# A change to a kernel

A Trainium2 kernel in raw Bass. Each change is traced through the code before it is run; then its result is given, and at the end why.

## The inputs

From the reference program:

~~~python
D_MODEL = 1024
BATCH = 1
SEQ = 256
DEPTH = 2
HEAD_DIM = 64
ATT_WIDTH = D_MODEL // 2
ATT_HEADS = ATT_WIDTH // HEAD_DIM
SG_WIDTH = D_MODEL // 4
SG_GROUPS = 4
SG_GROUP_DIM = SG_WIDTH // SG_GROUPS
CONV_WIDTH = D_MODEL // 4
MIX_WIDTH = ATT_WIDTH + SG_WIDTH + CONV_WIDTH
Q_OFF = 0
K_OFF = Q_OFF + ATT_WIDTH
V_OFF = K_OFF + ATT_WIDTH
SGU_OFF = V_OFF + ATT_WIDTH
SGV_OFF = SGU_OFF + SG_WIDTH
CA_OFF = SGV_OFF + SG_WIDTH
CG_OFF = CA_OFF + CONV_WIDTH
IN_COLS = CG_OFF + CONV_WIDTH
MOBA_BLOCK = 256
MOBA_TOPK = 3
Q_CHUNK = 128
SG_CHUNK = 128
CONV_TAPS = 31
ROPE_THETA = 10000.0
N_EXPERTS = 16
N_EXPERT_GROUPS = 4
EXPERTS_PER_GROUP = N_EXPERTS // N_EXPERT_GROUPS
TOP_K = 2
D_EXPERT = D_MODEL // 2
LN_EPS = 1e-5
NEG = -1e30
DEEPNORM_ALPHA = (2.0 * DEPTH) ** 0.25
DEEPNORM_BETA = (8.0 * DEPTH) ** -0.25
kernel_name = "hymba_moba_gmlp_conformer_grouped_moe"
_drawn_inputs = setup_inputs
def setup_inputs(seed: int = 0) -> dict:
    key = jax.random.key(seed)
    ks = jax.random.split(key, 24)
    f32 = jnp.float32
    nrm = lambda k, shape, sc: jax.random.normal(k, shape, f32) * sc
    gain = lambda k, shape: 1.0 + 0.02 * jax.random.normal(k, shape, f32)
    return {
        "x": jax.random.normal(ks[0], (BATCH, SEQ, D_MODEL), f32),
        "ln_in_g": gain(ks[1], (D_MODEL,)),
        "ln_in_b": nrm(ks[2], (D_MODEL,), 0.02),
        "w_in": nrm(ks[3], (DEPTH, D_MODEL, IN_COLS), D_MODEL ** -0.5),
        "w_out": nrm(ks[4], (DEPTH, MIX_WIDTH, D_MODEL), MIX_WIDTH ** -0.5 * DEEPNORM_BETA),
        "sg_ln_g": gain(ks[5], (DEPTH, SG_WIDTH)),
        "sg_ln_b": nrm(ks[6], (DEPTH, SG_WIDTH), 0.02),
        "sg_w": nrm(ks[7], (DEPTH, SG_GROUPS, SG_CHUNK, SG_CHUNK), SG_CHUNK ** -0.5),
        "sg_b": gain(ks[8], (DEPTH, SG_GROUPS, SG_CHUNK)),
        "conv_w": nrm(ks[9], (DEPTH, CONV_TAPS, CONV_WIDTH), CONV_TAPS ** -0.5),
        "conv_b": nrm(ks[10], (DEPTH, CONV_WIDTH), 0.02),
        "conv_ln_g": gain(ks[11], (DEPTH, CONV_WIDTH)),
        "conv_ln_b": nrm(ks[12], (DEPTH, CONV_WIDTH), 0.02),
        "ln_mix_g": gain(ks[13], (DEPTH, D_MODEL)),
        "ln_mix_b": nrm(ks[14], (DEPTH, D_MODEL), 0.02),
        "w_router": nrm(ks[15], (D_MODEL, N_EXPERTS), D_MODEL ** -0.5),
        "router_bias": nrm(ks[16], (N_EXPERTS,), 0.01),
        "w_gate": nrm(ks[17], (DEPTH, N_EXPERTS, D_MODEL, D_EXPERT), D_MODEL ** -0.5),
        "w_up": nrm(ks[18], (DEPTH, N_EXPERTS, D_MODEL, D_EXPERT), D_MODEL ** -0.5),
        "w_down": nrm(ks[19], (DEPTH, N_EXPERTS, D_EXPERT, D_MODEL), D_EXPERT ** -0.5 * DEEPNORM_BETA),
        "ln_ffn_g": gain(ks[20], (DEPTH, D_MODEL)),
        "ln_ffn_b": nrm(ks[21], (DEPTH, D_MODEL), 0.02),
    }
def setup_inputs(seed=0):
    import zlib
    import numpy as np
    out = dict(_drawn_inputs(seed))
    spreads = {}
    factors = {'sg_ln_g': 14.596,
     'sg_ln_b': 17.202,
     'sg_b': 4.627,
     'conv_b': 3.012,
     'conv_ln_g': 4.413,
     'conv_ln_b': 8.0}
    for name, (base, spread) in spreads.items():
        noise = np.random.default_rng([zlib.crc32(name.encode()), seed]).standard_normal(out[name].shape)
        drawn = base * np.exp(spread * noise) if base else spread * noise
        out[name] = __import__('jax').numpy.asarray(drawn.astype(out[name].dtype))
    for name, factor in factors.items():
        out[name] = (out[name] * factor).astype(out[name].dtype)
    return out
~~~

## The kernel

This version passes the check below. Parts that the changes do not touch are left out, as marked.

~~~python
import math
from contextlib import ExitStack
import numpy as np
import concourse.bass as bass
from concourse import mybir
ALU = mybir.AluOpType
ACT = mybir.ActivationFunctionType
AX_X = mybir.AxisListType.X
F32 = mybir.dt.float32
BF16 = mybir.dt.bfloat16
I32 = mybir.dt.int32
P = 128
SEQ = 256
TB = SEQ // P
D = 1024
KC = D // P
DEPTH = 2
HD = 64
# ... lines 19 to 26 left out
EXPERTS = 16
EGROUPS = 4
PER_GROUP = EXPERTS // EGROUPS
DE = 512
FC = DE // P
PAIRS = EXPERTS // 2
# ... lines 33 to 36 left out
ALPHA = (2.0 * DEPTH) ** 0.25
SCALE = HD ** -0.5
BANK = 512
UNIT = 4096
RING = 8
SLABS = 5 + 2
PAIR_UNITS = 6
LAYER_UNITS = SLABS + PAIR_UNITS * PAIRS
SLAB_COLS = [2048, 0, 512, 1536, 1024]
BODY = 4
# ... lines 47 to 56 stand in the diff
    inv = (10000.0 ** (-np.arange(half, dtype=np.float64) / half)).astype(np.float32)
    ang = np.arange(SEQ, dtype=np.float32)[:, None] * inv[None, :]
    for b in range(TB):
        t[:, T_COS + b * half:T_COS + (b + 1) * half] = np.cos(ang[b * P:(b + 1) * P].astype(np.float64))
        t[:, T_SIN + b * half:T_SIN + (b + 1) * half] = np.sin(ang[b * P:(b + 1) * P].astype(np.float64))
    t[:, T_IOTA:T_IOTA + SLOTS] = np.arange(SLOTS)
# ... lines 63 to 69 stand in the diff
def trunk(nc, x, ln_in_g, ln_in_b, w_in, w_out, sg_ln_g, sg_ln_b, sg_w, sg_b, conv_w, conv_b,
          conv_ln_g, conv_ln_b, ln_mix_g, ln_mix_b, w_router, router_bias, w_gate, w_up, w_down,
          ln_ffn_g, ln_ffn_b, table, out):
    with ExitStack() as ctx:
        def sb(name, shape, dt=F32):
            return ctx.enter_context(nc.sbuf_tensor(name, [P] + shape, dt))
        def sem(name):
            return ctx.enter_context(nc.semaphore(name))
        bank = [ctx.enter_context(nc.psum_tensor(f"bank{i}", [P, BANK], F32)) for i in range(8)]
        ring = sb("ring", [RING, UNIT])
# ... lines 80 to 85 stand in the diff
        uv = sb("uv", [TB, 2 * SG])
        v_rows = mix[:, :, 0:ATT]
# ... lines 88 to 99 stand in the diff
        ones_bf = sb("ones_bf", [P], BF16)
        ident_bf = sb("ident_bf", [P], BF16)
        mask_bf = sb("mask_bf", [2 * P], BF16)
        half_neg = sb("half_neg", [1])
        stats = sb("stats", [TB, 2, 6])
        mv = sb("mv", [TB, 2])
        n_ln = TB + DEPTH * LN_TILES
        var_eps = sb("var_eps", [n_ln])
        rstd = sb("rstd", [n_ln])
# ... lines 109 to 123 left out
        by_cos = [area_b[:, i * 1024:i * 1024 + 512] for i in range(2)]
        by_sin = [area_b[:, i * 1024 + 512:i * 1024 + 1024] for i in range(2)]
        qkT = area_b[:, 0:2048].rearrange("p (i c t) -> p i c t", i=2, c=HEADS // 2)
        probT = area_b[:, :].rearrange("p (g n) -> p g n", g=6)
        xe = area_a[:, 0:1024].rearrange("p (c s) -> p c s", c=KC)
        silu = area_a[:, 1024:1536]
        hid = area_a[:, 1536:2048]
        hidT = area_a[:, 2048:2560].rearrange("p (c s) -> p c s", c=FC)
        y = area_b[:, 0:1024]
# ... lines 133 to 139 stand in the diff
        orders = area_b[:, 0:3 * P]
        cmp = area_b[:, 2048:2048 + 2 * TB * EXPERTS * PER_GROUP].rearrange("p (i n) -> p i n", i=2)
# ... lines 142 to 148 stand in the diff
        table_in = sem("table_in")
# ... lines 150 to 155 stand in the diff
        casts = sem("casts")
        pool_const = sem("pool_const")
# ... lines 158 to 170 stand in the diff
        glu_ready = sem("glu_ready")
        convT_pe = sem("convT_pe")
# ... lines 173 to 186 left out
        probT_pe = sem("probT_pe")
        probT_ready = sem("probT_ready")
# ... lines 189 to 196 stand in the diff
        before_pe = sem("before_pe")
        routed = sem("routed")
        acc_init = sem("acc_init")
        dve_step = sem("dve_step")
        class Pass:
            def __init__(self, name, used_sem, landed_sems, unit0, used0, pair0, rounds):
# ... lines 203 to 207 left out
                self.used = used_sem
# ... lines 209 to 214 left out
        for l in range(DEPTH):
# ... lines 216 to 221 left out
            passes.append((m, o))
# ... lines 223 to 226 left out
        def bcast_row(ap1d, n):
            return ap1d.rearrange("(a n) -> a n", a=1).to_broadcast([P, n])
        block = ctx.enter_context(nc.Block())
        @block.sync
        def _(sp):
# ... lines 232 to 239 stand in the diff
                sp.dma_start(sgb_rows, sg_b.rearrange("l g t -> (l g) t")).then_inc(setup_in, 16)
# ... lines 241 to 248 stand in the diff
                        sp.dma_start(dst[:, :, i, :],
                                     src.rearrange("(a l) n -> a l n", a=1).to_broadcast([P, DEPTH, SG]))\
                          .then_inc(small_in, 16)
            def load_slab(l, i, n):
                if n >= RING:
                    sp.wait_ge(used, n - RING + 1)
                dst = unit_at(n).rearrange("p (c n) -> p c n", c=KC)
                if i < 5:
                    src = w_in[l].rearrange("(p c) n -> p c n", c=KC)[:, :, SLAB_COLS[i]:SLAB_COLS[i] + BANK]
                else:
                    src = w_out[l].rearrange("(p c) n -> p c n", c=KC)[:, :, (i - 5) * BANK:(i - 4) * BANK]
                sp.dma_start(dst, src).then_inc(landed[n % RING], 16)
            def load_pairs(l, ps, rnd, it):
                for j in range(BODY):
                    first = it * (2 * BODY) + 2 * j
                    for u in range(PAIR_UNITS):
                        k = PAIR_UNITS * j + u
                        turn = rnd * (ITERS * BODY * PAIR_UNITS) + it * (BODY * PAIR_UNITS)
                        sp.wait_ge(ps.used, turn + (ps.used0 + k - RING + 1))
                        half = u // 2 if u < 4 else u - 4
# ... lines 269 to 272 left out
                        src = w[:, bass.ds(first, 2), half * 2048:(half + 1) * 2048]
# ... lines 274 to 276 left out
            for l in range(DEPTH):
# ... lines 278 to 284 left out
                with sp.Fori(0, ITERS) as it:
                    load_pairs(l, main, 0, it)
                sp.wait_ge(routed, l + 1)
                n = sp.value_load(fullest[0:1, l:l + 1], min_val=0, max_val=SEQ)
                with sp.If(n > SLOTS):
                    sp.wait_ge(used, (l + 1) * LAYER_UNITS)
                    sp.sem_inc(more.used, RING)
                    with sp.Fori(0, ROUNDS - 1) as rnd:
                        with sp.Fori(0, ITERS) as it:
# ... lines 294 to 300 stand in the diff
        def _(pe):
            pe.wait_ge(table_in, 16)
            def setup():
                pe.wait_ge(setup_in, 16 * 4)
                pe.wait_ge(sgw_masked, 1)
                nt = DEPTH * TAPS + DEPTH
                for cb in range(CB):
                    pe.transpose(bank[3][:, cb * nt:(cb + 1) * nt], taps_rows[:, cb * P:(cb + 1) * P],
                                 ident[0:nt, 0:nt])
                pe.transpose(bank[3][:, 256:256 + DEPTH * GROUPS], sgb_rows,
                             ident[0:DEPTH * GROUPS, 0:DEPTH * GROUPS]).then_inc(setup_pe, 1)
                for n in range(DEPTH * GROUPS):
# ... lines 313 to 327 stand in the diff
                for c in range(KC):
                    mm = pe.matmul(dst[:, :], xT[:, c, b * P:(b + 1) * P], w[:, c, :],
                                   start=c == 0, stop=c == KC - 1)
                if b == TB - 1:
                    mm.then_inc(used, 1)
# ... lines 333 to 336 left out
            def experts(l, ps, rnd, it):
                s = ps.s
                pairs_before = rnd * PAIRS + it * BODY
                def nth(name, j, k=1, per=1):
                    pe.wait_ge(s[name], pairs_before * per + ((ps.pair0 + j) * per + k))
# ... lines 342 to 346 left out
                def gather(j):
                    nth("pick", j, 1, 2)
                    for c in range(KC):
                        for b in range(TB):
                            mm = pe.matmul(bank[c // 4][:, (c % 4) * P:(c % 4 + 1) * P], h[:, b, c::KC],
                                           pick[:, b, :], start=b == 0, stop=b == TB - 1)
                        if c % 4 == 3:
                            mm.then_inc(s["gathered"], 1)
                    nth("pick", j, 2, 2)
                    if j >= 2:
                        nth("added", j - 2, 3, 4)
                    elif j == 1:
                        nth("back", 0)
                    for b in range(TB):
# ... lines 361 to 368 stand in the diff
                                k = 4 * (u // 2) + c
                                mm = pe.matmul(bank[2 + u % 2][e * SLOTS:(e + 1) * SLOTS, :],
                                               xe[:, k, e * SLOTS:(e + 1) * SLOTS], w[:, e, c, :],
                                               start=k == 0, stop=k == KC - 1)
# ... lines 373 to 382 stand in the diff
                    for u in range(2):
                        w = landed_unit(PAIR_UNITS * j + 4 + u).rearrange("p (e c n) -> p e c n", e=2, c=2)
                        for n in range(2):
                            for c in range(2):
                                for e in range(2):
                                    k = 2 * u + c
                                    mm = pe.matmul(bank[5 + n][e * SLOTS:(e + 1) * SLOTS, :],
                                                   hidT[:, k, e * SLOTS:(e + 1) * SLOTS],
                                                   w[:, e, c, n * BANK:(n + 1) * BANK],
                                                   start=k == 0, stop=k == FC - 1)
                        mm.then_inc(ps.used, 1)
                def combine(j):
                    nth("y", j, 2, 2)
# ... lines 396 to 401 stand in the diff
                                       y[:, n * BANK:(n + 1) * BANK], start=True, stop=True)
                        mm.then_inc(s["comb"], 1)
                gather(0)
                for j in range(BODY):
# ... lines 406 to 423 stand in the diff
                    for c in range(KC):
                        mm = pe.matmul(bank[4 + k // 2][:, (k % 2) * SEQ:(k % 2 + 1) * SEQ],
                                       w[:, c, k * P:(k + 1) * P], xT[:, c, :], start=c == 0, stop=c == KC - 1)
                mm.then_inc(used, 1)
# ... lines 428 to 510 left out
                                       v_rows[:, kb, hd * HD:(hd + 1) * HD], start=kb == 0, stop=kb == 1)
                mm.then_inc(pv_pe, 1)
# ... lines 513 to 538 stand in the diff
                pe.matmul(bank[5][:, 0:16], before_bf[:, :], mask_row[:, 0, :], start=True, stop=True)
                pe.matmul(bank[5][:, 16:32], ones_bf[:, :], mask_row[:, 0, :], start=True, stop=False)
                pe.matmul(bank[5][:, 16:32], before_bf[:, :], mask_row[:, 1, :], start=False, stop=True)
                pe.matmul(bank[5][:, 32:48], ones_bf[:, :], mask_row[:, 0, :], start=True, stop=False)
# ... lines 543 to 548 stand in the diff
                n = pe.value_load(fullest[0:1, l:l + 1], min_val=0, max_val=SEQ)
                with pe.If(n > SLOTS):
                    with pe.Fori(0, ROUNDS - 1) as rnd:
                        with pe.Fori(0, ITERS) as it:
# ... lines 553 to 562 stand in the diff
                    act.activation(xT[:, 0:4, b * P:(b + 1) * P],
                                   bank[2 * b][:, :].rearrange("p (c t) -> p c t", c=4), ACT.Copy).then_inc(tr_act, 1)
            def experts(l, ps, rnd, it):
                s = ps.s
                pairs_before = rnd * PAIRS + it * BODY
                units_before = pairs_before * PAIR_UNITS
                def nth(name, j, k=1, per=1):
                    act.wait_ge(s[name], pairs_before * per + ((ps.pair0 + j) * per + k))
                def tokens(j):
                    for half in range(2):
                        nth("gathered", j, half + 1, 2)
                        act.activation(xe[:, 4 * half:4 * half + 4, :],
                                       bank[half][:, :].rearrange("p (c s) -> p c s", c=4), ACT.Copy)\
                           .then_inc(s["xe"], 1)
                    nth("pick_t", j)
                    act.activation(back[j % 2], bank[7][:, 0:SEQ].rearrange("p (b t) -> p b t", b=TB), ACT.Copy)\
                       .then_inc(s["back"], 1)
                tokens(0)
                for j in range(BODY):
                    act.wait_ge(ps.used, units_before + (ps.used0 + PAIR_UNITS * j + 4))
                    act.activation(silu, bank[2][:, :], ACT.Silu).then_inc(s["silu"], 1)
                    if j < BODY - 1:
                        tokens(j + 1)
                    act.wait_ge(ps.used, units_before + (ps.used0 + PAIR_UNITS * (j + 1)))
# ... lines 587 to 598 stand in the diff
                for b in range(TB):
                    act.activation(uv[:, b, :], bank[6 + b][:, :], ACT.Gelu_apprx_tanh).then_inc(gelu_ready, 1)
                for b in range(TB):
                    act.wait_ge(qkT_pe, 4 * l + 2 * b + 1)
                    act.activation(qkT[:, 0, :, b * P:(b + 1) * P],
                                   bank[b][:, :].rearrange("p (c t) -> p c t", c=4), ACT.Copy).then_inc(qkT_act, 1)
                act.wait_ge(v0_pe, l + 1)
                act.activation(v_rows[:, 0, :], bank[4][:, :], ACT.Copy).then_inc(v_ready, 1)
                for qb in range(TB):
                    act.wait_ge(max_ready, TB * l + qb + 1)
                    for hd in range(HEADS):
                        if qb == 0:
                            src, dst = bank[6 + hd % 2][:, (hd // 2) * P:(hd // 2 + 1) * P], prob0[:, hd, :]
                        else:
                            src = bank[2 * (hd // 4) + hd % 2][:, (hd // 2 % 2) * SEQ:(hd // 2 % 2 + 1) * SEQ]
                            dst = prob1[:, hd, :]
                        act.activation(dst, src, ACT.Exp, bias=neg_max[:, qb, hd:hd + 1], scale=SCALE,
                                       accum_out=row_sum[:, qb, hd:hd + 1]).then_inc(exp_done, 1)
# ... lines 617 to 629 stand in the diff
                act.wait_ge(routed, l + 1)
                n = act.value_load(fullest[0:1, l:l + 1], min_val=0, max_val=SEQ)
# ... lines 632 to 636 left out
        def _(pool):
            norms = [0]
            def inverse_deviations(n):
                for _ in range(n):
                    i = norms[0]
                    norms[0] += 1
                    pool.wait_ge(ln_var, i + 1)
                    pool.tensor_tensor(rstd[:, i:i + 1], var_eps[:, i:i + 1], half_neg[:, :], ALU.pow)\
                        .then_inc(ln_rstd, 1)
# ... lines 646 to 657 stand in the diff
                    a = by_cos[b].rearrange("p (h x d) -> p h x d", h=HEADS, x=2)
                    s = by_sin[b].rearrange("p (h x d) -> p h x d", h=HEADS, x=2)
                    o = qk_rows[:, b, i * ATT:(i + 1) * ATT].rearrange("p (h x d) -> p h x d", h=HEADS, x=2)
# ... lines 661 to 672 stand in the diff
        @block.vector
        def _(dve):
            steps = [0]
            def step(ins):
                steps[0] += 1
                ins.then_inc(dve_step, 1)
# ... lines 679 to 691 stand in the diff
            def norm_apply(i, src, dst, b, gain, shift, signal):
                step(dve.scalar_tensor_tensor(out=dst, in0=src, scalar=mv[:, b, 0:1], in1=gain,
                                              op0=ALU.subtract, op1=ALU.mult))
# ... lines 695 to 706 stand in the diff
                    dve.tensor_copy(xT[:, 4:8, b * P:(b + 1) * P],
                                    bank[2 * b + 1][:, :].rearrange("p (c t) -> p c t", c=4)).then_inc(tr_dve, 1)
            def rotary_products(l, i):
                for b in range(TB):
                    src = bank[2 * i + b][:, :].rearrange("p (h d) -> p h d", d=HD // 2)
                    if i == 1:
                        dve.wait_ge(rot_done, 2 * TB * l + b + 1)
                    for t0, dst in ((T_COS, by_cos[b]), (T_SIN, by_sin[b])):
                        angle = tab[:, t0 + b * 32:t0 + (b + 1) * 32].unsqueeze(1).to_broadcast([P, 16, 32])
                        ins = dve.tensor_tensor(dst.rearrange("p (h d) -> p h d", d=HD // 2), src, angle, ALU.mult)
                    ins.then_inc(rot_products, 1)
            def routing(l):
# ... lines 719 to 756 left out
                for b in range(TB):
                    ins = dve.scalar_tensor_tensor(out=numbered[:, b, :], in0=bank[5][:, b * 16:(b + 1) * 16], scalar=1.0,
# ... lines 759 to 766 left out
            def experts(l, ps, rnd, it):
# ... lines 768 to 770 left out
                def nth(name, j, k=1, per=1):
                    dve.wait_ge(s[name], pairs_before * per + ((ps.pair0 + j) * per + k))
# ... lines 773 to 788 left out
                def add_back(j):
                    for k in range(4):
                        b, n = k // 2, k % 2
                        nth("comb", j, k + 1, 4)
                        a = acc[:, b, n * BANK:(n + 1) * BANK]
                        dve.tensor_tensor(a, a, bank[(7, 4)[k % 2]][:, :], ALU.add).then_inc(s["added"], 1)
                picks(0)
                for j in range(BODY):
                    if j < BODY - 1:
                        picks(j + 1)
                    nth("silu", j)
                    dve.tensor_tensor(hid, silu, bank[3][:, :], ALU.mult).then_inc(s["hid"], 1)
# ... lines 801 to 814 stand in the diff
                    dve.tensor_copy(tapsT[:, :, :], bank[3][:, 0:CB * nt].rearrange("p (c k) -> p c k", c=CB))
                    dve.tensor_copy(sgbT[:, :], bank[3][:, 256:256 + DEPTH * GROUPS])
                    for n in range(DEPTH):
# ... lines 818 to 828 stand in the diff
                        tap = tapsT[:, cb, l * TAPS + k:l * TAPS + k + 1]
                        src = glu[:, cb, k:k + SEQ]
                        if k == 0:
                            ins = dve.tensor_scalar(conv[:, cb, :], src, tap,
                                                    tapsT[:, cb, DEPTH * TAPS + l:DEPTH * TAPS + l + 1], ALU.mult, ALU.add)
                        else:
                            dve.wait_ge(conv_step, CB * TAPS * l + n - 1)
                            ins = dve.scalar_tensor_tensor(out=conv[:, cb, :], in0=src, scalar=tap,
                                                           in1=conv[:, cb, :], op0=ALU.mult, op1=ALU.add)
                        ins.then_inc(conv_step, 1)
                if l == 0:
                    dve.wait_ge(small_in, 16 * 7)
                    dve.tensor_copy(before_bf[:, :], orders[:, 0:P]).then_inc(casts, 1)
                    dve.tensor_copy(ident_bf[:, :], ident).then_inc(casts, 1)
                    dve.tensor_copy(mask_bf[:, :], orders[:, P:3 * P]).then_inc(casts, 1)
                    dve.wait_ge(casts, 3)
                dve.wait_ge(used, l * LAYER_UNITS + 2)
                rotary_products(l, 0)
                dve.wait_ge(used, l * LAYER_UNITS + 3)
# ... lines 848 to 858 left out
                for qb in range(TB):
                    for i in range((2, 4)[qb]):
                        dve.wait_ge(scores_pe, 6 * l + 2 * qb + i + 1)
                        if qb == 0:
                            src = bank[6 + i][:, :].rearrange("p (h k) -> p h k", h=4)
                            dst = row_max[:, 0, i::2]
                        else:
                            src = bank[i][:, :].rearrange("p (h k) -> p h k", h=2)
                            dst = row_max[:, 1, 4 * (i // 2) + i % 2:4 * (i // 2) + i % 2 + 3:2]
                        ins = dve.tensor_reduce(dst, src, AX_X, ALU.max)
                    step(ins)
                    dve.tensor_scalar(neg_max[:, qb, :], row_max[:, qb, :], -SCALE, None, ALU.mult).then_inc(max_ready, 1)
                dve.wait_ge(spatial_pe, l + 1)
                for b in range(TB):
                    for g in range(GROUPS):
                        ins = dve.scalar_tensor_tensor(
# ... lines 875 to 878 left out
                ins.then_inc(sg_out, 1)
# ... lines 880 to 882 left out
                step(dve.reciprocal(row_inv[:, :, :], row_sum[:, :, :]))
                dve.wait_ge(pv_pe, TB * (l + 1))
                for qb in range(TB):
                    dve.tensor_tensor(mix[:, qb, 0:ATT].rearrange("p (h d) -> p h d", h=HEADS),
                                      bank[4 + qb][:, :].rearrange("p (h d) -> p h d", h=HEADS),
# ... lines 888 to 906 stand in the diff
                with dve.Fori(0, ITERS) as it:
                    experts(l, main, 0, it)
                n = dve.value_load(fullest[0:1, l:l + 1], min_val=0, max_val=SEQ)
                with dve.If(n > SLOTS):
                    with dve.Fori(0, ROUNDS - 1) as rnd:
                        dve.tensor_scalar(slot[:, :, :, :], slot[:, :, :, :], -float(SLOTS), None, ALU.add)\
# ... lines 913 to 920 stand in the diff
def kernel(**inputs):
# ... lines 922 to 925 left out
    for name in _ORDER:
        a = np.ascontiguousarray(inputs[name])
        arrays[f"in_{name}"] = a
        args.append(nc.dram_tensor(f"in_{name}", a.shape, mybir.dt.from_np(a.dtype), kind="ExternalInput").ap())
    arrays["in_table"] = constants()
    args.append(nc.dram_tensor("in_table", (P, T_COLS), F32, kind="ExternalInput").ap())
    args.append(nc.dram_tensor("out_0", (1, SEQ, D), F32, kind="ExternalOutput").ap())
# ... lines 933 to 935 left out
~~~

## The check

Each version is built for the chip and then run in the instruction-level simulator with its race detector on. The run must end, and the outputs must be finite and agree with the reference within bounds. A version can fail by a data race, a semaphore race, a deadlock, NaN or inf, wrong values, a read of memory that it has not written, or a refusal by the build. The simulator fills memory that was never written with NaN and refuses most reads of bytes that still belong to an earlier tile.

## Change 1, to the kernel above

~~~diff
--- before.py
+++ after.py
@@ -47,10 +47,10 @@
 TURNS = BODY * PAIR_UNITS // RING
 ITERS = PAIRS // BODY
 assert BODY * PAIR_UNITS % RING == 0
-T_COS, T_SIN, T_IOTA, T_TIE, T_FOLD, T_ID, T_BEFORE, T_MASK = 0, 64, 128, 192, 208, 224, 352, 480
+T_COS, T_SIN, T_IOTA, T_TIE, T_ID, T_BEFORE, T_MASK = 0, 64, 128, 192, 208, 336, 464
 T_COLS = T_MASK + 256
 LN_TILES = 4 * TB
-ZERO_COLS = 512
+COL_NORMS = 2 * DEPTH
 def constants():
     t = np.zeros((P, T_COLS), np.float32)
     half = HD // 2
@@ -63,7 +63,6 @@
     t[:, T_TIE:T_TIE + 16] = (np.arange(4)[None, :] < np.arange(4)[:, None]).reshape(-1)
     r = np.arange(P)
     t[:, T_ID:T_ID + P] = r[:, None] == r[None, :]
-    t[:, T_FOLD:T_FOLD + EXPERTS] = r[:, None] % 32 == np.arange(EXPERTS)[None, :]
     t[:, T_BEFORE:T_BEFORE + P] = r[:, None] < r[None, :]
     t[:, T_MASK + P:T_MASK + 2 * P] = np.where(r[None, :] > r[:, None], np.float32(NEG), np.float32(0))
     return t
@@ -80,6 +79,7 @@
         h = sb("h", [TB, D])
         xT = sb("xT", [KC, SEQ])
         mix = sb("mix", [TB, D])
+        normal = mix
         acc = mix
         area_a = sb("area_a", [3072])
         area_b = sb("area_b", [3072])
@@ -88,12 +88,13 @@
         glu = sb("glu", [CB, PAD + SEQ])
         conv = mix[:, 0, 0:CB * SEQ].rearrange("p (c t) -> p c t", c=CB)
         ln_par = sb("ln_par", [2, D])
+        col_par = sb("col_par", [COL_NORMS, 2, KC])
         sg_ln = sb("sg_ln", [DEPTH, 2, SG])
         cv_ln = sb("cv_ln", [DEPTH, 2, CV])
         sgwT = sb("sgwT", [DEPTH, GROUPS, P])
         sgbT = sb("sgbT", [DEPTH * GROUPS])
         tapsT = sb("tapsT", [CB, DEPTH * TAPS + DEPTH])
-        w_rt = sb("w_rt", [KC, 32])
+        w_rt = sb("w_rt", [KC, EXPERTS])
         r_bias = sb("r_bias", [EXPERTS])
         tab = sb("tab", [T_BEFORE])
         before_bf = sb("before_bf", [P], BF16)
@@ -133,7 +134,6 @@
         back = [area_b[:, 1024 + 256 * i:1280 + 256 * i].rearrange("p (b t) -> p b t", b=TB) for i in range(2)]
         pick = area_b[:, 1536:1792].rearrange("p (b s) -> p b s", b=TB)
         pick_w = area_b[:, 1792:2048].rearrange("p (b s) -> p b s", b=TB)
-        parts = area_b[:, 0:SEQ]
         sgw_rows = area_a[:, 0:1024].rearrange("p (n s) -> p n s", n=DEPTH * GROUPS)
         taps_rows = area_a[0:DEPTH * TAPS + DEPTH, 1024:1280]
         sgb_rows = area_a[0:DEPTH * GROUPS, 1280:1408]
@@ -142,7 +142,6 @@
         rt_e, score, biased, rank, sel = (
             area_b[:, 2304 + 32 * i:2336 + 32 * i].rearrange("p (b e) -> p b e", b=TB) for i in range(5))
         ident = tab[:, T_ID:T_ID + P]
-        fold = tab[:, T_FOLD:T_FOLD + EXPERTS]
         iota = tab[:, T_IOTA:T_IOTA + SLOTS]
         tie = tab[:, T_TIE:T_TIE + 16].rearrange("p (i j) -> p i j", i=4)
         x_in = sem("x_in")
@@ -150,6 +149,7 @@
         setup_in = sem("setup_in")
         small_in = sem("small_in")
         par_in = sem("par_in")
+        col_par_in = sem("col_par_in")
         out_done = sem("out_done")
         landed = [sem(f"landed{i}") for i in range(RING)]
         used = sem("used")
@@ -158,13 +158,16 @@
         sgw_masked = sem("sgw_masked")
         setup_pe = sem("setup_pe")
         setup_copied = sem("setup_copied")
+        norm_ready = sem("norm_ready")
         h_ready = sem("h_ready")
+        result_ready = sem("result_ready")
         ln_var = sem("ln_var")
         ln_rstd = sem("ln_rstd")
         tr_pe = sem("tr_pe")
         tr_act = sem("tr_act")
         tr_dve = sem("tr_dve")
         sig_ready = sem("sig_ready")
+        gain_step = sem("gain_step")
         gelu_ready = sem("gelu_ready")
         sgv_ready = sem("sgv_ready")
         conv_step = sem("conv_step")
@@ -189,8 +192,6 @@
         pv_pe = sem("pv_pe")
         att_out = sem("att_out")
         proj_pe = sem("proj_pe")
-        parts_pe = sem("parts_pe")
-        parts_copied = sem("parts_copied")
         router_pe = sem("router_pe")
         router_exp = sem("router_exp")
         mask_ready = sem("mask_ready")
@@ -232,8 +233,11 @@
             for b in range(TB):
                 sp.dma_start(h[:, b, :], x[0, b * P:(b + 1) * P, :]).then_inc(x_in, 16)
             sp.dma_start(tab[:, :], table[:, 0:T_BEFORE]).then_inc(table_in, 16)
-            sp.dma_start(ln_par[:, 0, :], bcast_row(ln_in_g, D)).then_inc(par_in, 16)
-            sp.dma_start(ln_par[:, 1, :], bcast_row(ln_in_b, D)).then_inc(par_in, 16)
+            for i, (src_in, src_mix, src_ffn) in enumerate(((ln_in_g, ln_mix_g, ln_ffn_g), (ln_in_b, ln_mix_b, ln_ffn_b))):
+                sp.dma_start(col_par[:, 0, i, :], src_in.rearrange("(p c) -> p c", c=KC)).then_inc(col_par_in, 16)
+                sp.dma_start(col_par[:, 1::2, i, :], src_mix.rearrange("l (p c) -> p l c", c=KC)).then_inc(col_par_in, 16)
+                sp.dma_start(col_par[:, 2::2, i, :], src_ffn[0:DEPTH - 1].rearrange("l (p c) -> p l c", c=KC))\
+                  .then_inc(col_par_in, 16)
             def load_setup():
                 sp.dma_start(taps_rows[0:DEPTH * TAPS, :], conv_w.rearrange("l k c -> (l k) c")).then_inc(setup_in, 16)
                 sp.dma_start(taps_rows[DEPTH * TAPS:, :], conv_b).then_inc(setup_in, 16)
@@ -241,8 +245,9 @@
                 sp.dma_start(sgw_rows, sg_w.rearrange("l g t s -> t (l g) s")).then_inc(setup_in, 16)
             def load_small():
                 sp.dma_start(orders, table[:, T_BEFORE:T_COLS]).then_inc(small_in, 16)
-                sp.wait_ge(pool_const, 4)
-                sp.dma_start(w_rt[:, :, 0:EXPERTS], w_router.rearrange("(p c) n -> p c n", c=KC)).then_inc(small_in, 16)
+                sp.dma_start(ln_par[:, 0, :], bcast_row(ln_in_g, D)).then_inc(par_in, 16)
+                sp.dma_start(ln_par[:, 1, :], bcast_row(ln_in_b, D)).then_inc(par_in, 16)
+                sp.dma_start(w_rt[:, :, :], w_router.rearrange("(p c) n -> p c n", c=KC)).then_inc(small_in, 16)
                 sp.dma_start(r_bias[:, :], bcast_row(router_bias, EXPERTS)).then_inc(small_in, 16)
                 for dst, g, s in ((sg_ln, sg_ln_g, sg_ln_b), (cv_ln, conv_ln_g, conv_ln_b)):
                     for i, src in enumerate((g, s)):
@@ -294,7 +299,7 @@
                             load_pairs(l, more, rnd, it)
                     sp.wait_ge(more.used, RING + (ROUNDS - 1) * PAIRS * PAIR_UNITS)
             for b in range(TB):
-                sp.wait_ge(h_ready, 2 * TB * DEPTH + b + 1)
+                sp.wait_ge(result_ready, b + 1)
                 sp.dma_start(out[0, b * P:(b + 1) * P, :], h[:, b, :]).then_inc(out_done, 16)
             sp.wait_ge(out_done, 16 * TB)
         @block.tensor
@@ -313,15 +318,15 @@
                     mm = pe.transpose(bank[6 + n // 4][:, (n % 4) * P:(n % 4 + 1) * P], sgw_rows[:, n, :], ident)
                     if n % 4 == 3:
                         mm.then_inc(setup_pe, 1)
-            def turn(src, b, stage):
+            def turn(src, b):
                 for half in range(2):
                     dst = bank[2 * b + half]
                     for c in range(4):
                         mm = pe.transpose(dst[:, c * P:(c + 1) * P], src[:, b, 4 * half + c::KC], ident)
                     mm.then_inc(tr_pe, 1)
-            def wait_xT(stage):
-                pe.wait_ge(tr_act, 2 * (stage + 1))
-                pe.wait_ge(tr_dve, 2 * (stage + 1))
+            def wait_xT(stage, b):
+                pe.wait_ge(tr_act, TB * stage + b + 1)
+                pe.wait_ge(tr_dve, TB * stage + b + 1)
             def block_slab(n, b, dst):
                 wait_unit(pe, n)
                 w = unit_at(n).rearrange("p (c n) -> p c n", c=KC)
@@ -361,8 +366,9 @@
                         mm = pe.transpose(bank[7][:, b * P:(b + 1) * P], pick_w[:, b, :], ident)
                     mm.then_inc(s["pick_t"], 1)
                 def gate_up(j):
-                    nth("xe", j, 2, 2)
                     for u in range(4):
+                        if u % 2 == 0:
+                            nth("xe", j, u // 2 + 1, 2)
                         w = landed_unit(PAIR_UNITS * j + u).rearrange("p (e c n) -> p e c n", e=2, c=4)
                         for c in range(4):
                             for e in range(2):
@@ -373,10 +379,8 @@
                         mm.then_inc(ps.used, 1)
                 def turn_hid(j):
                     nth("hid", j)
-                    if j >= 1:
-                        nth("added", j - 1, 4, 4)
                     for c in range(FC):
-                        mm = pe.transpose(bank[4][:, c * P:(c + 1) * P], hid[:, c::FC], ident)
+                        mm = pe.transpose(bank[2][:, c * P:(c + 1) * P], hid[:, c::FC], ident)
                     mm.then_inc(s["hid_t"], 1)
                 def down(j):
                     nth("hidT", j)
@@ -396,6 +400,8 @@
                     nth("back", min(j + 1, BODY - 1))
                     for k in range(4):
                         b, n = k // 2, k % 2
+                        if k == 1 and j:
+                            nth("added", j - 1, 4, 4)
                         if k >= 2:
                             nth("added", j, k - 1, 4)
                         mm = pe.matmul(bank[(7, 4)[k % 2]][:, :], back[j % 2][:, b, :],
@@ -406,18 +412,20 @@
                     gate_up(j)
                     if j:
                         combine(j - 1)
-                    if j < BODY - 1:
+                    elif j < BODY - 1:
                         gather(j + 1)
                     turn_hid(j)
+                    if j and j < BODY - 1:
+                        gather(j + 1)
                     down(j)
                 combine(BODY - 1)
                 nth("added", BODY - 1, 4, 4)
             for l in range(DEPTH):
                 u0 = l * LAYER_UNITS
                 for b in range(TB):
-                    pe.wait_ge(h_ready, 2 * TB * l + b + 1)
-                    turn(h, b, 3 * l)
-                wait_xT(3 * l)
+                    pe.wait_ge(norm_ready, 2 * TB * l + b + 1)
+                    turn(normal, b)
+                wait_xT(3 * l, TB - 1)
                 wait_unit(pe, u0)
                 w = unit_at(u0).rearrange("p (c n) -> p c n", c=KC)
                 for k in (2, 3, 0, 1):
@@ -513,26 +521,22 @@
                 pe.wait_ge(conv_out, l + 1)
                 for b in range(TB):
                     pe.wait_ge(att_out, TB * l + b + 1)
-                    turn(mix, b, 3 * l + 1)
-                wait_xT(3 * l + 1)
-                for b in range(TB):
+                    turn(mix, b)
+                for b in range(TB):
+                    wait_xT(3 * l + 1, b)
                     for n in range(2):
                         mm = block_slab(u0 + 5 + n, b, bank[4 + 2 * b + n])
-                    if b == 0:
-                        mm.then_inc(proj_pe, 1)
-                for b in range(TB):
-                    pe.wait_ge(h_ready, 2 * TB * l + TB + b + 1)
-                    turn(h, b, 3 * l + 2)
-                wait_xT(3 * l + 2)
-                for c in range(KC):
-                    g = slice(32 * (c % 4), 32 * (c % 4 + 1))
-                    mm = pe.matmul(bank[6][g, 0:SEQ], w_rt[:, c, :], xT[:, c, :], start=c < 4, stop=c >= 4,
-                                   tile_position=(0, 32 * (c % 4)))
-                mm.then_inc(parts_pe, 1)
-                pe.wait_ge(parts_copied, l + 1)
-                for b in range(TB):
-                    mm = pe.matmul(bank[4][:, b * EXPERTS:(b + 1) * EXPERTS], parts[:, b * P:(b + 1) * P], fold,
-                                   start=True, stop=True)
+                        if b == 0:
+                            mm.then_inc(proj_pe, 1)
+                for b in range(TB):
+                    pe.wait_ge(norm_ready, 2 * TB * l + TB + b + 1)
+                    turn(normal, b)
+                    wait_xT(3 * l + 2, b)
+                    if l == 0 and b == 0:
+                        pe.wait_ge(small_in, 16 * 7)
+                    for c in range(KC):
+                        mm = pe.matmul(bank[4][:, b * EXPERTS:(b + 1) * EXPERTS], xT[:, c, b * P:(b + 1) * P],
+                                       w_rt[:, c, :], start=c == 0, stop=c == KC - 1)
                 mm.then_inc(router_pe, 1)
                 pe.wait_ge(mask_ready, l + 1)
                 pe.wait_ge(casts, 3)
@@ -543,6 +547,7 @@
                 pe.matmul(bank[5][:, 32:48], ones_bf[:, :], mask_row[:, 1, :], start=False, stop=True)\
                   .then_inc(before_pe, 1)
                 main, more = passes[l]
+                pe.wait_ge(h_ready, 2 * TB * (l + 1))
                 with pe.Fori(0, ITERS) as it:
                     experts(l, main, 0, it)
                 pe.wait_ge(routed, l + 1)
@@ -553,10 +558,17 @@
                             experts(l, more, rnd, it)
         @block.scalar
         def _(act):
-            def next_params(n, gain, shift, free_after):
+            def next_params(gain, shift, free_after):
                 act.wait_ge(h_ready, free_after)
                 act.dma_start(ln_par[:, 0, :], bcast_row(gain, D)).then_inc(par_in, 16)
                 act.dma_start(ln_par[:, 1, :], bcast_row(shift, D)).then_inc(par_in, 16)
+            def scaled_columns(stage, norm):
+                for b in range(TB):
+                    act.wait_ge(tr_pe, 4 * stage + 2 * b + 1)
+                    for c in range(4):
+                        ins = act.activation(xT[:, c, b * P:(b + 1) * P], bank[2 * b][:, c * P:(c + 1) * P], ACT.Identity,
+                                             scale=col_par[:, norm, 0, c:c + 1], bias=col_par[:, norm, 1, c:c + 1])
+                    ins.then_inc(tr_act, 1)
             def copy_columns(stage):
                 for b in range(TB):
                     act.wait_ge(tr_pe, 4 * stage + 2 * b + 1)
@@ -587,12 +599,13 @@
                     for n in range(2):
                         act.activation(y[:, n * BANK:(n + 1) * BANK], bank[5 + n][:, :], ACT.Copy)\
                            .then_inc(s["y"], 1)
+            act.wait_ge(col_par_in, 16 * 6)
             for l in range(DEPTH):
-                next_params(2 * l + 1, ln_mix_g[l], ln_mix_b[l], 2 * TB * l + TB)
-                copy_columns(3 * l)
+                scaled_columns(3 * l, 2 * l)
                 act.wait_ge(used, l * LAYER_UNITS + 1)
                 act.activation(conv_sig, bank[5][:, :].rearrange("p (c t) -> p c t", c=CB), ACT.Sigmoid)\
                    .then_inc(sig_ready, 1)
+                next_params(ln_mix_g[l], ln_mix_b[l], 2 * TB * l + TB)
                 act.wait_ge(conv_ln_done, TB * (l + 1))
                 act.activation(mix[:, :, ATT + SG:D], mix[:, :, ATT + SG:D], ACT.Silu).then_inc(conv_out, 1)
                 act.wait_ge(used, l * LAYER_UNITS + 4)
@@ -617,13 +630,11 @@
                 act.wait_ge(used, l * LAYER_UNITS + 5)
                 act.activation(v_rows[:, 1, :], bank[5][:, :], ACT.Copy).then_inc(v_ready, 1)
                 copy_columns(3 * l + 1)
-                copy_columns(3 * l + 2)
-                next_params(2 * l + 2, ln_ffn_g[l], ln_ffn_b[l], 2 * TB * l + 2 * TB)
-                act.wait_ge(parts_pe, l + 1)
-                act.activation(parts, bank[6][:, 0:SEQ], ACT.Copy).then_inc(parts_copied, 1)
+                scaled_columns(3 * l + 2, 2 * l + 1)
                 act.wait_ge(router_pe, l + 1)
                 act.activation(rt_e[:, :, :], bank[4][:, 0:TB * EXPERTS].rearrange("p (b e) -> p b e", b=TB),
                                ACT.Exp, scale=-1.0).then_inc(router_exp, 1)
+                next_params(ln_ffn_g[l], ln_ffn_b[l], 2 * TB * l + 2 * TB)
                 main, more = passes[l]
                 with act.Fori(0, ITERS) as it:
                     experts(l, main, 0, it)
@@ -646,12 +657,19 @@
             pool.memset(half_neg[:, :], -0.5).then_inc(pool_const, 1)
             pool.memset(ones_bf[:, :], 1.0).then_inc(pool_const, 1)
             pool.memset(glu[:, :, 0:PAD], 0.0).then_inc(pool_const, 1)
-            pool.memset(w_rt[:, :, :], 0.0).then_inc(pool_const, 1)
-            pool.wait_ge(pool_const, 4)
+            pool.wait_ge(pool_const, 3)
             inverse_deviations(TB)
             pool.wait_ge(setup_in, 16 * 4)
             pool.affine_select(out=sgw_rows, in_=sgw_rows, compare_op=ALU.is_ge, fill=0.0, base=0,
                                pattern=[[0, DEPTH * GROUPS], [-1, P]], channel_multiplier=1).then_inc(sgw_masked, 1)
+            products = [0]
+            def gain_and_shift(b, first):
+                pool.wait_ge(norm_ready, first + b + 1)
+                pool.wait_ge(par_in, 32 * (first // TB + 1))
+                pool.tensor_tensor(h[:, b, :], normal[:, b, :], ln_par[:, 0, :], ALU.mult).then_inc(gain_step, 1)
+                products[0] += 1
+                pool.wait_ge(gain_step, products[0])
+                pool.tensor_tensor(h[:, b, :], h[:, b, :], ln_par[:, 1, :], ALU.add).then_inc(h_ready, 1)
             def rotate(l, i):
                 for b in range(TB):
                     pool.wait_ge(rot_products, 2 * TB * l + 2 * i + b + 1)
@@ -661,12 +679,17 @@
                     pool.tensor_tensor(o[:, :, 0, :], a[:, :, 0, :], s[:, :, 1, :], ALU.subtract)
                     pool.tensor_tensor(o[:, :, 1, :], a[:, :, 1, :], s[:, :, 0, :], ALU.add).then_inc(rot_done, 1)
             for l in range(DEPTH):
+                for b in range(TB):
+                    gain_and_shift(b, 2 * TB * l)
                 rotate(l, 0)
                 rotate(l, 1)
                 inverse_deviations(TB)
                 inverse_deviations(TB)
-                inverse_deviations(TB)
-                for b in range(TB):
+                for b in range(TB):
+                    inverse_deviations(1)
+                    gain_and_shift(b, 2 * TB * l + TB)
+                for b in range(TB):
+                    pool.wait_ge(tr_pe, 4 * (3 * l + 2) + 2 * b + 2)
                     pool.wait_ge(h_ready, 2 * TB * l + TB + b + 1)
                     pool.tensor_scalar(acc[:, b, :], h[:, b, :], ALPHA, 1.0, ALU.mult, ALU.mult).then_inc(acc_init, 1)
                 inverse_deviations(TB)
@@ -679,13 +702,15 @@
                 dve.wait_ge(dve_step, steps[0])
             norms = [0]
             def norm_stats(src, b, width):
-                i = norms[0]
-                norms[0] += 1
                 parts = max(1, width // BANK)
                 w = width // parts
                 for k in range(parts):
                     ins = dve.bn_stats(stats[:, b, k, :], src[:, k * w:(k + 1) * w])
                 step(ins)
+                return norm_variance(b, parts)
+            def norm_variance(b, parts):
+                i = norms[0]
+                norms[0] += 1
                 step(dve.bn_aggr(mv[:, b, :], stats[:, b, 0:parts, :]))
                 dve.tensor_scalar(var_eps[:, i:i + 1], mv[:, b, 1:2], EPS, None, ALU.add).then_inc(ln_var, 1)
                 return i
@@ -695,12 +720,22 @@
                 dve.wait_ge(ln_rstd, i + 1)
                 dve.scalar_tensor_tensor(out=dst, in0=dst, scalar=rstd[:, i:i + 1], in1=shift,
                                          op0=ALU.mult, op1=ALU.add).then_inc(signal, 1)
-            def layer_norm(src, dst, b, gain, shift, width, signal):
-                norm_apply(norm_stats(src, b, width), src, dst, b, gain, shift, signal)
+            def norm_center(i, src, b):
+                dve.wait_ge(ln_rstd, i + 1)
+                dve.tensor_scalar(normal[:, b, :], src, mv[:, b, 0:1], rstd[:, i:i + 1], ALU.subtract, ALU.mult)\
+                   .then_inc(norm_ready, 1)
             def layer_norms(src, dst, gain, shift, width, signal):
                 i = [norm_stats(src(b), b, width) for b in range(TB)]
                 for b in range(TB):
                     norm_apply(i[b], src(b), dst(b), b, gain, shift, signal)
+            def scaled_columns(stage, norm):
+                for b in range(TB):
+                    dve.wait_ge(tr_pe, 4 * stage + 2 * b + 2)
+                    for c in range(4):
+                        ins = dve.tensor_scalar(xT[:, 4 + c, b * P:(b + 1) * P], bank[2 * b + 1][:, c * P:(c + 1) * P],
+                                                col_par[:, norm, 0, 4 + c:5 + c], col_par[:, norm, 1, 4 + c:5 + c],
+                                                ALU.mult, ALU.add)
+                    ins.then_inc(tr_dve, 1)
             def copy_columns(stage):
                 for b in range(TB):
                     dve.wait_ge(tr_pe, 4 * stage + 2 * b + 2)
@@ -801,14 +836,18 @@
                     if j:
                         add_back(j - 1)
                     nth("hid_t", j)
-                    dve.tensor_copy(hidT, bank[4][:, :].rearrange("p (c s) -> p c s", c=FC)).then_inc(s["hidT"], 1)
+                    dve.tensor_copy(hidT, bank[2][:, :].rearrange("p (c s) -> p c s", c=FC)).then_inc(s["hidT"], 1)
                 add_back(BODY - 1)
                 nth("added", BODY - 1, 4, 4)
-            dve.wait_ge(x_in, 16 * TB)
-            dve.wait_ge(par_in, 32)
-            layer_norms(lambda b: h[:, b, :], lambda b: h[:, b, :], ln_par[:, 0, :], ln_par[:, 1, :], D, h_ready)
+            x_norm = []
+            for b in range(TB):
+                dve.wait_ge(x_in, 16 * (b + 1))
+                x_norm.append(norm_stats(h[:, b, :], b, D))
+            for b in range(TB):
+                norm_center(x_norm[b], h[:, b, :], b)
+            dve.wait_ge(col_par_in, 16 * 6)
             for l in range(DEPTH):
-                copy_columns(3 * l)
+                scaled_columns(3 * l, 2 * l)
                 if l == 0:
                     dve.wait_ge(setup_pe, DEPTH + 1)
                     nt = DEPTH * TAPS + DEPTH
@@ -818,11 +857,12 @@
                         ins = dve.tensor_copy(sgwT[:, n, :, :], bank[6 + n][:, :].rearrange("p (g t) -> p g t", g=GROUPS))
                     ins.then_inc(setup_copied, 1)
                     dve.wait_ge(setup_copied, 1)
-                    dve.wait_ge(pool_const, 4)
+                    dve.wait_ge(pool_const, 3)
                 dve.wait_ge(sig_ready, l + 1)
                 dve.tensor_tensor(glu[:, :, PAD:PAD + SEQ], bank[4][:, :].rearrange("p (c t) -> p c t", c=CB),
                                   conv_sig, ALU.mult).then_inc(glu_ready, 1)
                 dve.wait_ge(glu_ready, l + 1)
+                dve.wait_ge(h_ready, 2 * TB * l + TB)
                 for k in range(TAPS):
                     for cb in range(CB):
                         n = CB * k + cb
@@ -888,19 +928,19 @@
                                       row_inv[:, qb, :].unsqueeze(2).to_broadcast([P, HEADS, HD]), ALU.mult)\
                        .then_inc(att_out, 1)
                 copy_columns(3 * l + 1)
-                dve.wait_ge(par_in, 32 * (2 * l + 2))
-                for b in range(TB):
-                    if b == 0:
-                        dve.wait_ge(proj_pe, l + 1)
-                    else:
-                        dve.wait_ge(used, l * LAYER_UNITS + 7)
+                for b in range(TB):
                     for n in range(2):
-                        ins = dve.scalar_tensor_tensor(out=h[:, b, n * BANK:(n + 1) * BANK],
-                                                       in0=h[:, b, n * BANK:(n + 1) * BANK], scalar=ALPHA,
-                                                       in1=bank[4 + 2 * b + n][:, :], op0=ALU.mult, op1=ALU.add)
+                        if b == 0:
+                            dve.wait_ge(proj_pe, 2 * l + n + 1)
+                        else:
+                            dve.wait_ge(used, l * LAYER_UNITS + 6 + n)
+                        half = h[:, b, n * BANK:(n + 1) * BANK]
+                        step(dve.scalar_tensor_tensor(out=half, in0=half, scalar=ALPHA,
+                                                      in1=bank[4 + 2 * b + n][:, :], op0=ALU.mult, op1=ALU.add))
+                        ins = dve.bn_stats(stats[:, b, n, :], half)
                     step(ins)
-                    layer_norm(h[:, b, :], h[:, b, :], b, ln_par[:, 0, :], ln_par[:, 1, :], D, h_ready)
-                copy_columns(3 * l + 2)
+                    norm_center(norm_variance(b, 2), h[:, b, :], b)
+                scaled_columns(3 * l + 2, 2 * l + 1)
                 routing(l)
                 dve.wait_ge(acc_init, TB * (l + 1))
                 main, more = passes[l]
@@ -913,8 +953,14 @@
                            .then_inc(more.s["renumber"], 1)
                         with dve.Fori(0, ITERS) as it:
                             experts(l, more, rnd, it)
-                dve.wait_ge(par_in, 32 * (2 * l + 3))
-                layer_norms(lambda b: acc[:, b, :], lambda b: h[:, b, :], ln_par[:, 0, :], ln_par[:, 1, :], D, h_ready)
+                if l < DEPTH - 1:
+                    norm = [norm_stats(acc[:, b, :], b, D) for b in range(TB)]
+                    for b in range(TB):
+                        norm_center(norm[b], acc[:, b, :], b)
+                else:
+                    dve.wait_ge(par_in, 32 * (2 * l + 3))
+                    layer_norms(lambda b: acc[:, b, :], lambda b: h[:, b, :], ln_par[:, 0, :], ln_par[:, 1, :], D,
+                                result_ready)
 _ORDER = ["x", "ln_in_g", "ln_in_b", "w_in", "w_out", "sg_ln_g", "sg_ln_b", "sg_w", "sg_b", "conv_w", "conv_b",
           "conv_ln_g", "conv_ln_b", "ln_mix_g", "ln_mix_b", "w_router", "router_bias", "w_gate", "w_up", "w_down",
           "ln_ffn_g", "ln_ffn_b"]
~~~

### Trace

1. Hunks in order.
- Constants: `T_FOLD` goes, `T_ID, T_BEFORE, T_MASK` become 208, 336, 464; `COL_NORMS` = 4; the fold fill goes.
- Buffers: `normal = mix` (also `acc`), new `col_par`, `w_rt` narrowed to 16, `parts` and `fold` dropped.
- Semaphores: `col_par_in`, `norm_ready`, `result_ready`, `gain_step` added; the `parts` pair dropped.
- SP: six `col_par` loads; the first `ln_par` load moves into `load_small`; `pool_const` wait dropped; the output waits on `result_ready`.
- PE: `turn(normal, b)`, per-block `wait_xT`, two `proj_pe` counts per layer, router straight into bank 4, experts reordered, hidden transpose moved from bank 4 to bank 2, `h_ready` wait before experts.
- ACT: `scaled_columns`; `next_params` moved.
- Pool: one memset fewer, `gain_and_shift`, `acc` init waits on `tr_pe`.
- DVE: `norm_center`, `scaled_columns`, an `h_ready` wait before the convolution, interleaved residual and statistics, new layer end.

2. Table. TIE is 192..208, ID 208..336, BEFORE 336..464, MASK 464..720. `table[:, T_BEFORE:T_COLS]` is 384 columns, matching `orders` of `3 * P`. Closed.

3. Is `col_par` laid out as the transposes need? `src[:, b, 4 * half + c::KC]` puts feature 8p+4·half+c on partition p; "(p c) -> p c" gives the same index. `1::2` is rows 1 and 3 (mix 0, 1) and `2::2` is row 2 (ffn 0, count DEPTH-1 = 1). The uses `2 * l` and `2 * l + 1` give 0, 1, 2, 3. Six loads meet `16 * 6`, and both ACT and DVE wait for that. Per-partition scale and bias are [P,1] operands, which the Trainium skill allows on ScalarE and VectorE; the PSUM data is the only PSUM input. Closed.

4. `norm_ready` counts: input 2, mix l=0 4, ffn l=0 6, mix l=1 8. PE waits 1,2 / 3,4 / 5,6 / 7,8. Pool waits `first + b + 1` with first 0, 2, 4, 6, the same values. `h_ready` now comes only from Pool; PE waits 4 and 8 before the experts, and DVE waits 2 and 6 before the convolution. `result_ready` gets 1 and 2 from the last `layer_norms`. All counts agree.

5. `par_in`: SP gives 32. ACT then adds 32 each after `h_ready` 2, 4, 6, 8, reaching 64, 96, 128, 160. Pool waits 32, 64, 96, 128; the final DVE wait is 32·5 = 160. Can two loads in flight mix their counts? Each pair starts after an `h_ready` that followed the full previous count, so no. Is there a cycle? The l=0 slabs are 7, below RING = 8, so they need no `used`, and `load_small` already had to run before DVE's casts. The call site of `load_small` is left out, but nothing printed places it behind a later wait.

6. Overwriting `normal`. Pool reads `mix` while layer l begins. The DVE convolution writes `mix[:, 0, ...]` only after `h_ready` 2·TB·l+TB, and ACT writes `v_rows` after `conv_ln_done`. The sigmoid's `conv_sig` is written before that; its definition is left out, so whether it shares bytes with `mix` is not shown. In mid-layer, DVE's `norm_center` writes `mix[:, b]` after `copy_columns(3l+1)`, whose `tr_pe` waits show both mix transposes finished. Pool's `acc` write waits for `tr_pe` 4·(3l+2)+2b+2 (normal read by PE) and for its own `h_ready`. At the layer end `norm_center` runs in place over `acc`, after `added`. Ordered in every printed line.

7. Writes to `h`. Pool's product follows `norm_ready`, which follows the DVE read of `h`; the sum waits for `gain_step`, which covers the Q7 read-after-write warning. The l=1 write of `h` follows DVE's last `added`, which follows combine on PE, and so every gather. The residual in layer l reads `h` after the convolution's `h_ready` wait. Closed.

8. `ln_rstd` order. Two for x, then per layer 2 + 2 + (1, 1) + 2, total 18 = `n_ln`, in the same order in which DVE calls `norm_variance`. Pool's `gain_and_shift(0)` sits between the two single calls; it needs `norm_ready` for block 0 only, which DVE signals before block 1's statistics, and `par_in` 64, issued by ACT before `conv_ln_done`. No cycle.

9. Projection and router. `proj_pe` rises by 2 per layer; DVE waits 2l+n+1. The second block waits `used` 6+n past the layer base, matching slabs 5 and 6. The step after each residual half precedes `bn_stats`. Stage 3l+2 transposes reuse banks 0..3, whose readers were waited for by `wait_xT(3l+1, b)` on both blocks. Its xT writes follow `tr_pe`, which is behind the slab matmuls in PE order; the Trainium skill says MATMULs complete in program order. Router output in bank 4 follows `norm_ready` for block 0, which follows DVE's reads of banks 4 and 5. `start` for b=1 clears bank 4's bits, but b=0's group is finished. `w_rt` is waited for through `small_in` 112 = 16·7: orders, `w_rt`, `r_bias` and four norm loads. Closed.

10. Bank 2 for the hidden transpose. `turn_hid(j)` waits `hid`, which follows `silu`, the reader of gate's bank 2. `gate_up(j+1)` rewrites bank 2 after `down(j)`, which waited `hidT(j)`. In `gate_up`, k = 4·(u//2)+c, so the first xe half suffices for u = 0, 1. Closed.

11. The dropped wait `nth("added", j - 1, 4, 4)`. For j=1 and 2, combine's first write to bank 7 is covered by `gather(j+1)` (`added(j-1)` ≥ 3) and by `back(j+1)`. For j=3 no gather follows: may `combine(3)` overwrite bank 7 while DVE adds `combine(2)`'s third part? DVE issues `add_back(2)` before `nth("hid_t", 3)` and the `hidT` copy; `down(3)` waits `hidT(3)` before `combine(3)`. The skill calls VectorE's queue strict FIFO, and each add also precedes that copy's wait. Bank 4 has the explicit k==1 wait. Covered.

12. New order at j=1: gate_up1, combine0, turn_hid1, gather2, down1. combine0 needs `back(1)` (gather1 ran at j=0), `y(0)`, `added(0, 1)` and `added(0, 2)`; DVE reaches `add_back(0)` after `hid(1)`, whose own wait, behind `picks(2)`, is `silu(1)`. gather2 needs `picks(2)`, issued at DVE's j=1 start, and `added(0, 3)`. ACT's `tokens(2)` needs gather2, then waits for down1, which PE reaches with `hidT(1)` and the landed units of its weights. At j=3, combine2 needs `back(3)` from the gather at j=2. The internal waits of `picks` are left out. No cycle is seen.

13. `pool_const` now has three memsets and every printed wait is 3; `ones_bf` reaches PE through DVE's wait before `mask_ready`.

14. Nothing printed fails. The riskiest access is `normal` sharing `mix` with the convolution and `acc`, closed by `dve.wait_ge(h_ready, 2 * TB * l + TB)` and Pool's `tr_pe` wait. The remaining doubt is the unseen place of `conv_sig`, a possible race only. The forecast is a pass.

Verdict before the run: it passes the check (chance of passing: 84 in 100).

### Result

The version failed with a semaphore race.

~~~text
SemaphoreRace: DVE (I-3986) waits for semaphore $100 x_in >= 16, which can be met by SP (I-52) (incremented it to 16) and also by SP (I-53) (incremented it to 32): on hardware the wait may pass after either.
~~~

## Trying a fix

SP's loop issues two loads of `h` with no wait between them, I-52 and I-53, each adding 16 to `x_in`. The message says that the DVE wait for 16 can be met by either. That is the b = 0 pass of `dve.wait_ge(x_in, 16 * (b + 1))`: a partial count need not belong to block 0, so `norm_stats` could read unlanded rows. The old wait for `16 * TB` counted both loads; the change's per-block wait set this off. A repair must make each wait name its own load. Restoring the full count would do, but would give up starting block 0 independently, so each block gets a semaphore. Printed waits on `col_par_in`, `setup_in`, `small_in` and `out_done` count whole batches; each later `par_in` pair follows `h_ready`. They need no mending.

~~~diff
--- before.py
+++ after.py
@@ -145,5 +145,5 @@
         iota = tab[:, T_IOTA:T_IOTA + SLOTS]
         tie = tab[:, T_TIE:T_TIE + 16].rearrange("p (i j) -> p i j", i=4)
-        x_in = sem("x_in")
+        x_in = [sem(f"x_in{b}") for b in range(TB)]
         table_in = sem("table_in")
         setup_in = sem("setup_in")
@@ -232,5 +232,5 @@
         def _(sp):
             for b in range(TB):
-                sp.dma_start(h[:, b, :], x[0, b * P:(b + 1) * P, :]).then_inc(x_in, 16)
+                sp.dma_start(h[:, b, :], x[0, b * P:(b + 1) * P, :]).then_inc(x_in[b], 16)
             sp.dma_start(tab[:, :], table[:, 0:T_BEFORE]).then_inc(table_in, 16)
             for i, (src_in, src_mix, src_ffn) in enumerate(((ln_in_g, ln_mix_g, ln_ffn_g), (ln_in_b, ln_mix_b, ln_ffn_b))):
@@ -842,5 +842,5 @@
             x_norm = []
             for b in range(TB):
-                dve.wait_ge(x_in, 16 * (b + 1))
+                dve.wait_ge(x_in[b], 16)
                 x_norm.append(norm_stats(h[:, b, :], b, D))
             for b in range(TB):
~~~

Each semaphore now receives exactly one load's 16, so only that load can meet its wait, and block 0 still starts without block 1. One more semaphore is taken, likely within the 256 on the core, of which some are reserved. A left-out use of `x_in` would break the build, but none is likely. The larger risk is a fault hidden behind this early stop, such as an overlap of `normal` with a left-out buffer; the printed orders of `mix`, `h` and the banks hold, so a pass is likelier. Chance of passing: 82 in 100.

The patched version passed the check.

The pass confirms that the reported race is gone and that no further fault hid behind it in the check; no chip run was made. The patch cures the fault: each wait has one load as its source. It adds no order between blocks and gives up none of the change, at the price of one more semaphore. The try's "must" was too strict: the wait for the full count, or a second load issued only after the first had completed, would also have removed the race.

## Why change 1 failed

The Trainium skill's DMA page gives the rule: a DMA's engines finish independently, and two DMAs in flight on one semaphore can fill each other's count. Before the change, one wait for the full total needed both loads complete, whichever finished first. On a chip `norm_stats` could read stale rows: the same page reports stale partitions in one test program with a shared semaphore (this kernel was not run on one).

The trace in hindsight. No step visited `x_in`. Step 1's DVE line lists `norm_center`, `scaled_columns` and the new layer end, but omits the replacement of `dve.wait_ge(x_in, 16 * TB)`. Step 5 asks whether two loads in flight mix their counts, but only for `par_in`, where the waited values 32, 64, 96, 128 and 160 each cover whole pairs. The same question put to `x_in` would have exposed the partial count.

Step 7 takes up the later writes of `h` and the residual's read of it. Its "Closed" holds for those, but the first read of `h` against its load is left untested. Step 14's "Nothing printed fails" is therefore false, and its remaining doubt, the place of `conv_sig`, is not where the run failed.

To carry over. When a change splits one wait for the total of several DMAs into per-part waits on the same semaphore, check whether a DMA that the smaller count does not include can add to it. That is safe when its increment is ordered after the wait or after the increments that the wait counts. Otherwise give each part its own semaphore, add such an order, or wait for the total.
